# A change to a kernel

A Trainium2 kernel in raw Bass. Each change is traced through the code before it is run; then its result is given, and at the end why.

## The inputs

From the reference program:

~~~python
D_MODEL = 1024
BATCH = 1
SEQ = 1024
DEPTH = 2
GRID_W = 64
CTX_LEN = 256
HEAD_DIM = 64
ROPE_THETA = 10000.0
EPS = 1e-6
ATTN_SCALE = HEAD_DIM ** -0.5
Q_BLOCK = 128
ATT_WIDTH = D_MODEL // 2
ATT_HEADS = ATT_WIDTH // HEAD_DIM
ATT_KV_HEADS = ATT_HEADS // 4
ATT_GROUP = ATT_HEADS // ATT_KV_HEADS
ATT_KV_WIDTH = ATT_KV_HEADS * HEAD_DIM
POOL_WINDOWS = (2, 4, 8, 16)
POOL_WIDTH = D_MODEL // 4
POOL_GROUP_DIM = POOL_WIDTH // len(POOL_WINDOWS)
NA_WIDTH = D_MODEL // 4
NA_HEADS = NA_WIDTH // HEAD_DIM
NA_KH_MAX = 8
NA_KW = 16
MIX_WIDTH = ATT_WIDTH + POOL_WIDTH + NA_WIDTH
IN_SPLITS = (ATT_WIDTH, ATT_KV_WIDTH, ATT_KV_WIDTH, ATT_WIDTH,
             POOL_WIDTH, POOL_WIDTH,
             NA_WIDTH, NA_WIDTH, NA_WIDTH, NA_WIDTH)
IN_OFFSETS = tuple(int(o) for o in np.cumsum((0,) + IN_SPLITS))
IN_WIDTH = IN_OFFSETS[-1]
SPLIT_POINTS = IN_OFFSETS[1:-1]
DEPTH_2 = 1
CHUNK = 64
PLE_DIM = 256
FOX_HEADS = 8
FOX_HEAD_DIM = 64
RWKV_HEADS = 8
DECAY_LORA = 64
def setup_inputs(seed=0):
    out = dict(first_inputs(seed))
    for name, value in second_inputs(seed + 1).items():
        if name != "x":
            out[name + "_2"] = value
    return out
def setup_inputs(seed=0):
    import zlib
    import numpy as np
    out = dict(_drawn_inputs(seed))
    spreads = {}
    factors = {'att_q_gain': 8.0,
     'att_k_gain': 8.0,
     'pool_scale': 3.705,
     'na_q_gain': 8.0,
     'na_k_gain': 8.0,
     'na_rpb': 8.0,
     'k_k_2': 3.84,
     'gn_g_2': 4.255,
     'gn_b_2': 22.029,
     'g_ple_2': 200.0,
     'g_ffn_2': 3.304,
     'conv_b_2': 3.218,
     'p_2': 8.0,
     'w_ple_gate_2': 8.0,
     'w_ple_up_2': 8.0}
    for name, (base, spread) in spreads.items():
        noise = np.random.default_rng([zlib.crc32(name.encode()), seed]).standard_normal(out[name].shape)
        drawn = base * np.exp(spread * noise) if base else spread * noise
        out[name] = __import__('jax').numpy.asarray(drawn.astype(out[name].dtype))
    for name, factor in factors.items():
        out[name] = (out[name] * factor).astype(out[name].dtype)
    return out
~~~

## The kernel

This version passes the check below. Parts that the changes do not touch are left out, as marked.

~~~python
from contextlib import ExitStack
import concourse.bass as bass
import numpy as np
from concourse import mybir
ACT = mybir.ActivationFunctionType
ALU = mybir.AluOpType
AX_X = mybir.AxisListType.X
F32 = mybir.dt.float32
F32R = mybir.dt.float32r
P = 128
D = 1024
KD = D // P
# ... lines 13 to 24 left out
NORM_TILES = 8
# ... lines 26 to 28 left out
CHUNK = 64
# ... lines 30 to 40 left out
def constants():
# ... lines 42 to 80 left out
    spread = np.zeros((2 * NORM_TILES, NORM_TILES, P), np.float32)
    for tile in range(NORM_TILES):
        for h in range(2):
            pick[h * HD:(h + 1) * HD, tile, 2 * tile + h] = 1.0 / HD
            spread[2 * tile + h, tile, h * HD:(h + 1) * HD] = 1.0
    running = np.ones((P, SEQ), np.float32)
    running[:, ::CHUNK] = 0.0
    return {
        "c_minus_row": minus_row, "c_running": running, "c_pick": pick, "c_spread": spread,
# ... lines 90 to 96 left out
        self.eng, self.sem, self.n = eng, sem, 0
# ... lines 98 to 101 left out
class Program:
    def __init__(self, nc, ins, out, stack):
        self.nc, self.ins, self.out, self.stack = nc, ins, out, stack
        self.acc = stack.enter_context(nc.psum_tensor("acc", [P, 2, 3 * BANK], F32))
        self.aux = stack.enter_context(nc.psum_tensor("aux", [P, 2, BANK], F32))
        self.names = 0
        self.semaphores = []
    def sbuf(self, st, name, shape, dtype=F32, side="left"):
        self.names += 1
        return st.enter_context(self.nc.sbuf_tensor(f"{name}_{self.names}", shape, dtype, side=side))
# ... lines 112 to 115 left out
    def pair(self, st, name, shape, side="left"):
        return (self.sbuf(st, name + "_hi", shape, F32R, side), self.sbuf(st, name + "_lo", shape, F32R, side))
    def sem(self, name):
        self.names += 1
        self.semaphores.append(self.nc.alloc_semaphore(f"{name}_{self.names}"))
        return self.semaphores[-1]
# ... lines 122 to 141 left out
    def __init__(self, pg, st, nk, ahead=None):
# ... lines 143 to 155 left out
    def __init__(self, pg, st, nk, tiles, raw=None, side="left", extra=(), parts=None):
        self.pg, self.tiles, self.extra = pg, tiles, extra
# ... lines 158 to 241 left out
def multiply(pg, pe, w, rhs, acc, chunks, nk, acc_ready, acc_free, n, turns=1, maker=None, beside=None):
# ... lines 243 to 304 left out
def gemm_store(pg, w_of, n, rhs, z, chunks, nk=KD, func=None, loads=()):
# ... lines 306 to 335 left out
def gemm_residual(pg, cn, w_of, n, rhs, x, parts, nk, store=None, squares=None, maker_in=None, beside_in=None, x_source=None, ahead=None, following=None, late=False):
# ... lines 337 to 339 left out
    with ExitStack() as st:
# ... lines 341 to 348 left out
        mean_ready, rms_ready, inverted = pg.sem("mean_ready"), pg.sem("rms_ready"), pg.sem("inverted")
# ... lines 350 to 352 left out
        with nc.Block() as block:
# ... lines 354 to 399 left out
            def _(dve):
# ... lines 401 to 431 left out
                elif squares:
# ... lines 433 to 436 left out
                    nc.vector.reciprocal(pg.rstd[:, 0:width // P], pg.rstd[:, 0:width // P]).then_inc(inverted, 1)
                    dve.wait_ge(inverted, 1)
            @block.scalar
            def _(act):
# ... lines 441 to 445 left out
                for t in range(n_here if store is not None or squares else 0):
# ... lines 447 to 453 left out
                    if beside and t >= 2:
                        beside.keep(act, t - 2)
# ... lines 456 to 466 left out
class Norm:
    def __init__(self, pg, cn, x, h, gain, u, rstd_all):
        self.pg, self.cn, self.x, self.h, self.gain, self.u, self.rstd_all = pg, cn, x, h, gain, u, rstd_all
        self.spread = pg.sem("x_spread")
# ... lines 471 to 481 left out
    def tensor(self, pe):
        nc, pg = self.pg.nc, self.pg
        for c in range(2):
# ... lines 485 to 487 left out
            mm.then_inc(self.spread, 1)
    def scalar(self, act):
        nc, pg = self.pg.nc, self.pg
        hi, lo = self.h
        for c in range(2):
            act.wait_ge(self.spread, c + 1)
# ... lines 494 to 516 left out
def part_tiles(pg, tiles, dst, loads=()):
# ... lines 518 to 539 left out
def head_norm(pg, cn, jobs, width, rope):
# ... lines 541 to 544 left out
    with ExitStack() as st:
        sq = pg.sbuf(st, "squares", [P, 2, width])
        pick = pg.sbuf(st, "pick", [P, NORM_TILES, 2 * NORM_TILES])
        spread = pg.sbuf(st, "spread", [2 * NORM_TILES, NORM_TILES, P])
        rstd = pg.sbuf(st, "rstd", [heads, width])
        if rope:
            turned, level = pg.sbuf(st, "turned", [P, SEQ]), pg.sbuf(st, "level", [P, SEQ])
        loaded, sq_ready, sq_used = pg.sem("operands_loaded"), pg.sem("squares_ready"), pg.sem("squares_used")
        rms_ready, inverted, spread_ready, normed = pg.sem("rms_ready"), pg.sem("inverted"), pg.sem("spread_ready"), pg.sem("normed")
        rot_ready, rot_used, level_ready, done = pg.sem("rot_ready"), pg.sem("rot_used"), pg.sem("level_ready"), pg.sem("done")
        with nc.Block() as block:
            @block.sync
            def _(sp):
                sp.dma_start(pick[:], I["c_pick"]).then_inc(loaded, 16)
                sp.dma_start(spread[:], I["c_spread"]).then_inc(loaded, 16)
# ... lines 560 to 568 left out
            def _(pe):
# ... lines 570 to 576 left out
                def spread_row(j):
                    if j == 0:
                        pe.wait_ge(inverted, 1)
                    if j >= 2:
                        pe.wait_ge(normed, j - 1)
                    for c0, cw in chunks:
                        mm = nc.tensor.matmul(pg.acc[:, j % 2, c0:c0 + cw], spread[0:heads, j, :], rstd[:, c0:c0 + cw],
# ... lines 584 to 598 left out
            def _(dve):
                dve.wait_ge(rms_ready, 1)
                nc.vector.reciprocal(rstd[:], rstd[:]).then_inc(inverted, 1)
# ... lines 602 to 606 left out
                def turn(j):
# ... lines 608 to 611 left out
                    nc.vector.tensor_tensor(turned[:], flat(pg.aux[:]), cn["sin"][:], ALU.mult).then_inc(rot_used, 1)
                    dve.wait_ge(rot_used, j + 1)
                    dve.wait_ge(level_ready, j + 1)
                    nc.vector.tensor_tensor(z[:, 0:SEQ], level[:], turned[:], ALU.add).then_inc(done, 1)
# ... lines 616 to 635 left out
def pair_attention(pg, cn, pairs, q_cols, totals, ring, first_idle, beside=None, mask=None, parts=None):
# ... lines 637 to 708 left out
    with ExitStack() as st:
# ... lines 710 to 723 left out
        out_copied, summed, inverted = pg.sem("out_copied"), pg.sem("summed"), pg.sem("inverted")
        spread, divided = pg.sem("spread"), pg.sem("divided")
# ... lines 726 to 743 left out
        with nc.Block() as block:
            @block.tensor
            def _(pe):
# ... lines 747 to 805 left out
                def values(e):
                    p, blk, i, t, q0, qn, skip, masked = exps[e]
                    pe.wait_ge(exp_done, per_exp * (e + 1))
                    if i == 0 and blk >= 2:
                        pe.wait_ge(inverted, 4 * (blk - 1))
# ... lines 811 to 814 left out
                def sums(blk):
                    first, last, p, q0, qn = blocks[blk]
                    pe.wait_ge(out_copied, blk + 1)
# ... lines 818 to 838 left out
            def _(act):
# ... lines 840 to 855 left out
                def copy_out(blk):
                    first, last, p, q0, qn = blocks[blk]
                    act.wait_ge(added, last + 1)
                    nc.scalar.copy(pairs[p].q[:, q0:q0 + qn], outs[blk % 2][:, 0:qn]).then_inc(out_copied, 1)
# ... lines 860 to 881 left out
                for b in part_last:
                    first, last, p, q0, qn = blocks[b]
                    act.wait_ge(divided, b + 1)
                    nc.scalar.copy(parts[0][:, p, q0:q0 + qn], pairs[p].q[:, q0:q0 + qn]).then_inc(part_rounded, 1)
            @block.vector
            def _(dve):
# ... lines 888 to 927 left out
                def invert(blk, piece):
# ... lines 929 to 931 left out
                    if piece == 0 and blk >= 1:
                        dve.wait_ge(divided, blk)
                    nc.vector.reciprocal(inverse[:, cols], outs[blk % 2][:, cols]).then_inc(inverted, 1)
                    if piece == 3:
                        dve.wait_ge(inverted, 4 * blk + 4)
                        out = pairs[p].q[:, q0:q0 + qn]
                        nc.vector.tensor_tensor(out, out, inverse[:, 0:qn], ALU.mult).then_inc(divided, 1)
# ... lines 939 to 950 left out
                dve.wait_ge(divided, len(blocks))
# ... lines 952 to 958 left out
            def _(pool):
# ... lines 960 to 965 left out
                for e in sorted(pool_adds):
# ... lines 967 to 984 left out
                    for b in part_after.get(e, ()):
                        first, last, p, q0, qn = blocks[b]
                        out, hi, lo = (ap[:, q0:q0 + qn] for ap in (pairs[p].q, parts[0][:, p], parts[1][:, p]))
                        pool.wait_ge(divided, b + 1)
# ... lines 989 to 993 left out
def attention_operands(pg, cn, l, mix, na, v_tok, k_twice, k_rest, table, inner, gates_in):
# ... lines 995 to 998 left out
    groups = []
    for t0 in range(0, n_tiles, 4):
        m = min(4, n_tiles - t0)
        groups.append(([mix[:, 5, t * P:(t + 1) * P] for t in range(t0, t0 + m)], v_tok[:, t0:t0 + m, :]))
    for j in range(2):
        for t0 in range(0, n_tiles, 4):
            m = min(4, n_tiles - t0)
            cols = na[:, 4 + j, t0 * P:(t0 + m) * P]
            groups.append(([na[:, 4 + j, t * P:(t + 1) * P] for t in range(t0, t0 + m)], cols.rearrange("p (a n) -> p a n", n=P)))
    with ExitStack() as st:
# ... lines 1009 to 1013 left out
        turned, copied, rounded, rest_cleared = pg.sem("turned"), pg.sem("turn_copied"), pg.sem("keys_rounded"), pg.sem("rest_cleared")
# ... lines 1015 to 1018 left out
        with nc.Block() as block:
# ... lines 1020 to 1029 left out
            def _(pe):
                def turn(g):
                    tiles, dst = groups[g]
# ... lines 1033 to 1036 left out
                    mm.then_inc(turned, 1)
# ... lines 1038 to 1045 left out
                turn(0)
                turn(1)
                keep_busy(pg, pg.acc[:, 0], 16)
                pe.wait_ge(masks_loaded, 32)
                flip_head(0)
                flip_head(1)
                for g in range(2, len(groups)):
                    turn(g)
                    if g in (3, 5):
                        flip_head(g // 2 + 1)
                for i in range(2 if gates else 0):
                    gates.product(pe, i)
                    gates.turn(pe, i)
            @block.gpsimd
            def _(pool):
                for h in range(NA_HEADS):
                    nc.gpsimd.memset(diag[:, h], 0.0).then_inc(cleared, 1)
                for h in range(NA_HEADS):
                    pool.wait_ge(filled, h + 1)
                    if h:
                        pool.wait_ge(inner_made, 4 * h)
                    nc.gpsimd.tensor_copy(inner[:, h], table[:, h, 3:13]).then_inc(inner_made, 1)
                    pool.wait_ge(inner_made, 4 * h + 1)
                    nc.gpsimd.memset(inner[0:64, h, 8:10], -NEG).then_inc(inner_made, 1)
                    nc.gpsimd.memset(inner[64:P, h, 0:1], -NEG).then_inc(inner_made, 1)
                    nc.gpsimd.memset(inner[64:P, h, 9:10], -NEG).then_inc(inner_made, 1)
                pool.wait_ge(inner_made, 4 * NA_HEADS)
            @block.scalar
            def _(act):
                for i in range(2):
                    for half in range(2):
                        h = 2 * i + half
                        act.wait_ge(cleared, h + 1)
                        act.dma_start(diag[64:P, h, 1:16, :], diagonals(h)).then_inc(placed[h], 16)
                        nc.scalar.copy(k_twice[half * HD:(half + 1) * HD, i, :], k[i * HD:(i + 1) * HD]).then_inc(rounded, 1)
                for g, (tiles, dst) in enumerate(groups):
                    act.wait_ge(turned, g + 1)
                    nc.scalar.copy(dst, pg.aux[:, g % 2, 0:len(tiles) * P].rearrange("p (a n) -> p a n", n=P)).then_inc(copied, 1)
                for i in range(2 if gates else 0):
                    gates.keep(act, i)
                act.wait_ge(rounded, 4)
                act.wait_ge(copied, len(groups))
            @block.vector
            def _(dve):
                across = lambda m: m[:].unsqueeze(1).to_broadcast([P, NA_SLOTS, GRID_W])
                nc.vector.memset(full(k_rest[HD:HD + 1]), 1.0).then_inc(rest_cleared, 1)
                dve.wait_ge(masks_loaded, 32)
                nc.vector.tensor_scalar(fill[:], mask[:], 1.0, -NEG, ALU.add, ALU.mult).then_inc(own, 1)
                for i in range(2):
                    dve.wait_ge(rounded, 2 * i + 2)
                    nc.vector.tensor_tensor(k_rest[0:HD, i, :], k[i * HD:(i + 1) * HD], full(k_twice[i * HD:(i + 1) * HD, i, :]),
                                            ALU.subtract).then_inc(rest_parted, 1)
                dve.wait_ge(own, 1)
                for h in range(NA_HEADS):
                    dve.wait_ge(flipped, h + 1)
                    nc.vector.tensor_tensor(table[:, h], pg.acc[:, h % 2, 0:n].rearrange("p (a n) -> p a n", n=GRID_W),
                                            across(mask), ALU.mult).then_inc(masked, 1)
                    dve.wait_ge(masked, h + 1)
                    nc.vector.tensor_tensor(table[:, h], table[:, h], across(fill), ALU.add).then_inc(filled, 1)
                for i in range(2 if gates else 0):
                    gates.add(dve, i)
                if gates:
                    dve.wait_ge(gates.added, 2)
                dve.wait_ge(filled, NA_HEADS)
                dve.wait_ge(rest_parted, 2)
                dve.wait_ge(rest_cleared, 1)
def neighbour_attention(pg, cn, units, v_of, pooling_in, ahead):
    nc = pg.nc
    n = len(units)
    rows = (slice(0, HD), slice(HD, P))
    groups, by_dve, by_act, before = [], [], [], [0]
    for i, (p, qb, pieces, bias, tiles) in enumerate(units):
        for first in (0, 4):
            for hh in range(2):
                if first < len(tiles):
                    groups.append((i, hh, first, min(4, len(tiles) - first)))
                    (by_act if first else by_dve).append(len(groups) - 1)
        before.append(len(groups))
    width = [sum(cw for c0, cw, k0 in u[2]) for u in units]
    local_before = [sum(len(u[2]) > 1 for u in units[:i]) for i in range(n)]
# ... lines 1126 to 1137 stand in the diff
        ahead.begin()
        n_mixed = len(pooling.chunks)
        by_dve += [len(groups) + m for m in range(n_mixed)]
        def wait_copied(eng, count):
            eng.wait_ge(dve_copied, sum(g < count for g in by_dve))
            if any(g < count for g in by_act):
                eng.wait_ge(act_copied, sum(g < count for g in by_act))
        with nc.Block() as block:
            @block.sync
            def _(sp):
                pooling.sync(sp)
                ahead.fetch(sp)
            @block.tensor
            def _(pe):
                def scores(i):
                    q, k, pieces, bias, tiles = units[i]
                    if i == 1:
                        keep_busy(pg, banks[0], 8)
                    if i >= 1:
                        pe.wait_ge(exp_done, 2 * i)
                    for j, (c0, cw, k0) in enumerate(pieces):
                        for hh in range(2):
                            mm = nc.tensor.matmul(pg.acc[:, hh, c0:c0 + cw], q[rows[hh]], k[rows[hh], k0:k0 + cw], start=True, stop=True)
                            if j == max(0, len(pieces) - 2):
                                mm.then_inc(ctx_scored, 1)
                            elif j == len(pieces) - 1:
                                mm.then_inc(scored, 1)
                def turn(i):
                    for t in range(before[i], before[i + 1]):
                        _, hh, first, m = groups[t]
                        pe.wait_ge(exp_done, 2 * i + hh + 1)
                        if t >= 3:
                            wait_copied(pe, t - 2)
                        for j in range(m):
                            mm = nc.tensor.transpose(banks[t % 3][:, j * P:(j + 1) * P], probs[:, i % 2, hh, (first + j) * P:(first + j + 1) * P],
                                                     cn["ident"][:])
                        mm.then_inc(turned, 1)
                def values(i):
                    tiles = units[i][4]
                    wait_copied(pe, before[i + 1])
                    pe.wait_ge(inverted, 2 * i + 2)
                    if i >= 1:
                        pe.wait_ge(out_copied, i)
                    for hh in range(2):
                        nc.tensor.matmul(spread[rows[hh]], inv_sums[:, i % 2, hh:hh + 1].to_broadcast([P, HD]), cn["ident"][:], start=True, stop=True)
                    for j, t in enumerate(tiles):
                        for hh in range(2):
                            mm = nc.tensor.matmul(value[rows[hh]], v_of(i, t, hh), probs_t[:, i % 2, hh, j], start=(j == 0), stop=(j == len(tiles) - 1))
                    mm.then_inc(out_ready, 1)
                for i in range(n + 2):
                    if i < n:
                        scores(i)
                    if i >= 2:
                        values(i - 2)
                    if 1 <= i <= n:
                        turn(i - 1)
                    if i == n:
                        for m in range(n_mixed):
                            t = len(groups) + m
                            wait_copied(pe, t - 2)
                            pooling.mix(pe, m, banks[t % 3]).then_inc(turned, 1)
            @block.vector
            def _(dve):
                def invert(i, hh):
                    dve.wait_ge(exp_done, 2 * i + hh + 1)
                    if i >= 2:
                        dve.wait_ge(out_ready, i - 1)
                    nc.vector.reciprocal(inv_sums[:, i % 2, hh:hh + 1], sums[:, i % 2, hh:hh + 1]).then_inc(inverted, 1)
                def ctx_maximum(i, hh):
                    local = width[i] - CTX
                    dve.wait_ge(ctx_scored, 2 * i + hh + 1)
                    if local == 0:
                        nc.vector.tensor_reduce(neg_max[:, i % 2, hh:hh + 1], pg.acc[:, hh, 0:CTX], AX_X, ALU.min).then_inc(max_ready, 1)
                    else:
                        nc.vector.tensor_reduce(ctx_max[:, i % 2, hh:hh + 1], pg.acc[:, hh, local:width[i]], AX_X, ALU.min).then_inc(ctx_done, 1)
                def maximum(i, hh):
                    local = width[i] - CTX
                    if local:
                        dve.wait_ge(scored, 2 * local_before[i] + hh + 1)
                        dve.wait_ge(ctx_done, 2 * local_before[i] + hh + 1)
                        s = pg.acc[:, hh, 0:local]
                        nc.vector.tensor_tensor_reduce(s, s, units[i][3][hh], 1.0, ctx_max[:, i % 2, hh:hh + 1], ALU.add, ALU.min,
                                                       neg_max[:, i % 2, hh:hh + 1]).then_inc(max_ready, 1)
                def copy(t):
                    i, hh, first, m = groups[t]
                    dve.wait_ge(turned, t + 1)
# ... lines 1224 to 1232 stand in the diff
                            ctx_maximum(i, hh)
# ... lines 1234 to 1248 stand in the diff
                    act.wait_ge(max_ready, 2 * i + hh + 1)
                    if i >= 2:
                        act.wait_ge(turned, before[i - 1])
                        act.wait_ge(inverted, 2 * (i - 2) + hh + 1)
                    nc.scalar.activation(probs[:, i % 2, hh, 0:width[i]], pg.acc[:, hh, 0:width[i]], ACT.Exp,
                                         scale=-1.0, bias=neg_max[:, i % 2, hh:hh + 1], accum_out=sums[:, i % 2, hh:hh + 1]).then_inc(exp_done, 1)
                def copy(t):
                    i, hh, first, m = groups[t]
                    act.wait_ge(turned, t + 1)
                    if i >= 2:
                        act.wait_ge(out_ready, i - 1)
                    nc.scalar.copy(probs_t[:, i % 2, hh, first:first + m], banks[t % 3][:, 0:m * P].rearrange("p (a n) -> p a n", n=P)).then_inc(act_copied, 1)
                for i in range(n + 2):
                    if i < n:
                        exponential(i, 0)
# ... lines 1264 to 1271 stand in the diff
                        for t in range(before[i - 1], before[i]):
                            if t in by_act:
# ... lines 1274 to 1299 stand in the diff
        self.pg, self.cn, self.rows, self.l, self.mod, self.groups, self.slots, self.banks = pg, cn, rows, l, mod, groups, slots, banks
        self.act_c, bias, gain, self.gains = given
        self.bias, self.gain = bias[:, l], gain[:, l]
        self.loaded = [pg.sem("weights_loaded") for _ in slots]
        self.acc_ready, self.copied, self.turned, self.added = pg.sem("mod_ready"), pg.sem("row_copied"), pg.sem("rows_turned"), pg.sem("mod_added")
        self.own = pg.sem("gains_made")
    def fetch(self, queue, i):
        n = len(self.slots)
        if i >= n:
            queue.wait_ge(self.acc_ready, i - n + 1)
        first = 4 * self.groups[i]
        tiles = self.pg.ins["w_mod"][self.l, first:first + 4].rearrange("t p k n -> p t k n")
        queue.dma_start(self.slots[i % n], tiles).then_inc(self.loaded[i % n], 16)
    def product(self, pe, i):
        n = len(self.slots)
        pe.wait_ge(self.loaded[i % n], 16 * (i // n + 1))
        if i >= 2:
            pe.wait_ge(self.added, i - 1)
        for k in range(KD):
            for c in range(4):
                mm = self.pg.nc.tensor.matmul(self.banks[i % 2][32 * c:32 * c + 32, 0:P], self.act_c[:, k, :], self.slots[i % n][:, c, k, :],
                                              start=(k == 0), stop=(k == KD - 1))
        mm.then_inc(self.acc_ready, 1)
    def keep(self, act, i):
        act.wait_ge(self.acc_ready, i + 1)
        self.pg.nc.scalar.copy(self.rows[:, i, :], self.banks[i % 2][:, 0:P]).then_inc(self.copied, 1)
    def turn(self, pe, i):
        pe.wait_ge(self.copied, i + 1)
        self.pg.nc.tensor.transpose(self.banks[i % 2][:, P:2 * P], self.rows[:, i, :], self.cn["ident"][:]).then_inc(self.turned, 1)
    def add(self, dve, i):
        dve.wait_ge(self.turned, i + 1)
        first = 4 * self.groups[i]
        turned = self.banks[i % 2][:, P:2 * P].rearrange("p (c r) -> p c r", r=32)[:, :, 0:2]
        self.pg.nc.vector.tensor_tensor(self.mod[:, first:first + 4, :], turned, self.bias[:, first:first + 4].unsqueeze(2).to_broadcast([P, 4, 2]),
                                        ALU.add).then_inc(self.added, 1)
    def scales(self, dve, after):
        dve.wait_ge(self.added, after)
        step = Counter(dve, self.own)
        for s, g in enumerate(self.gains):
            step.done(self.pg.nc.vector.tensor_scalar(g[:], self.mod[:, KD:2 * KD, s], 1.0, None, ALU.add))
            step.done(self.pg.nc.vector.tensor_tensor(g[:], g[:], self.gain, ALU.mult))
def opening(pg, cn, x, scratch, mod, given, cond, weights):
    nc, I = pg.nc, pg.ins
    act_c, bias, gain, gains = given
    total, squares, _, rstd_all = scratch
    raw, w_hi, w_lo = weights
    small, cond_ready, x_loaded = pg.sem("small_loaded"), pg.sem("cond_ready"), pg.sem("ctx_loaded")
    tile_loaded = [pg.sem("x_loaded") for _ in range(KD)]
    sq_ready, sq_added = pg.sem("squares_ready"), pg.sem("squares_added")
    mean_ready, rms_ready, inverted = pg.sem("mean_ready"), pg.sem("rms_ready"), pg.sem("inverted")
    spread, kept = pg.sem("x_spread"), pg.sem("x_rstd")
    w_loaded, w_rounded, w_parted = pg.sem("first_weights_loaded"), pg.sem("weights_rounded"), pg.sem("weights_parted")
    ones = pg.ones[:].to_broadcast([P, KD * P]).rearrange("p (k n) -> p k n", n=P)
    with ExitStack() as st:
        slots = pg.sbuf(st, "weights", [P, 4, 4, KD, P])
        m = Modulation(pg, cn, pg.sbuf(st, "rows", [P, 4, P]), 0, mod, given, [2, 3, 0, 1], [slots[:, s] for s in range(4)], [pg.acc[:, b, 0:BANK] for b in range(2)])
        with nc.Block() as block:
            @block.sync
            def _(sp):
                sp.dma_start(cond[:, 0], I["c"]).then_inc(small, 16)
                sp.dma_start(cond[:, 1], I["c_ctx"]).then_inc(small, 16)
                for l in range(DEPTH):
                    sp.dma_start(bias[:, l], I["b_mod"][l]).then_inc(small, 16)
                    sp.dma_start(gain[:, l], I["norm_gain"][l]).then_inc(small, 16)
                for k in range(0, KD, 2):
                    sp.dma_start(x[:, k, 0:SEQ], I["x"][:, k]).then_inc(tile_loaded[k], 16)
                for i in (0, 2):
                    m.fetch(sp, i)
                for j in range(2):
                    sp.dma_start(raw[:, j], I["w_in"][0, j]).then_inc(w_loaded, 16)
            @block.scalar
            def _(act):
                act.dma_start(x[:, :, SEQ:TOK], I["ctx"]).then_inc(x_loaded, 16)
                for k in range(1, KD, 2):
                    act.dma_start(x[:, k, 0:SEQ], I["x"][:, k]).then_inc(tile_loaded[k], 16)
                for i in (1, 3):
                    m.fetch(act, i)
                act.wait_ge(small, 16 * (2 + 2 * DEPTH))
                nc.scalar.activation(act_c[:].rearrange("p k (r s) -> p s k r", s=2), cond[:].unsqueeze(3).to_broadcast([P, 2, KD, 16]),
                                     ACT.Silu).then_inc(cond_ready, 1)
# ... lines 1380 to 1387 left out
                for c, (c0, cw) in enumerate(BOTH):
                    act.wait_ge(spread, c + 1)
                    nc.scalar.copy(rstd_all[:, c0:c0 + cw], pg.aux[:, c % 2, 0:cw]).then_inc(kept, 1)
                for i in range(4):
                    m.keep(act, i)
# ... lines 1393 to 1402 left out
            def _(pe):
# ... lines 1404 to 1407 left out
                pe.wait_ge(inverted, 1)
                for c, (c0, cw) in enumerate(BOTH):
# ... lines 1410 to 1414 left out
                    mm.then_inc(spread, 1)
# ... lines 1416 to 1420 left out
            def _(dve):
# ... lines 1422 to 1427 left out
                nc.vector.reciprocal(pg.rstd[:], pg.rstd[:]).then_inc(inverted, 1)
# ... lines 1429 to 1434 left out
                dve.wait_ge(inverted, 1)
class Pooling:
    def __init__(self, pg, st, l, z, out, parts):
        self.pg, self.l, self.z, self.out = pg, l, z, out
# ... lines 1439 to 1451 left out
            self.plan += [("copy", tile, part) for part in range(len(parts))]
# ... lines 1453 to 1502 left out
    def keep(self, dve, m, src):
        tile, c0, cw = self.chunks[m]
        return self.pg.nc.vector.tensor_scalar(self.out[:, tile, c0:c0 + cw], src[:, 0:cw], self.scale[:, tile:tile + 1], None, ALU.mult)
def project(pg, cn, l, x, h, mix, na, pool_z, spare, square_parts, mod, gain_x, gain_c, gates_dram, weights, opened):
# ... lines 1507 to 1520 left out
    units = []
    for j in (0, 1, 2, 3, 4, 6, 7, 8, 9):
        gain = (0 if j < 4 else 1) if j < 6 else (2 if j < 8 else 3)
        units += [(tiles[j][1], c0, cw, gain, j < 5 and c0 < SEQ, chunk_at[j, c]) for c, (c0, cw) in enumerate(tiles[j][2])]
# ... lines 1525 to 1527 left out
    order += [("keep", s) for s in range(n_first)]
    order += [("split", 2), ("load", 4), ("split", 3), ("load", 5)]
    rots = [u for u, unit in enumerate(units) if unit[4]]
    for s in range(n_first, len(chunks)):
        j, c, c0, cw = chunks[s]
        at = s - n_first
        unit = at // 2 if at % 2 == 0 and at // 2 < len(units) else None
# ... lines 1535 to 1539 left out
        order.append(("keep", s))
        if unit is not None:
            order.append(("scale", unit))
            if unit + 1 < len(units):
# ... lines 1544 to 1554 left out
    with ExitStack() as st:
# ... lines 1556 to 1559 left out
        stage, _, cos, sin, rstd, turned, level, free = spare
# ... lines 1561 to 1570 left out
        inverted, normed, rot_ready = pg.sem("inverted"), pg.sem("normed"), pg.sem("rot_ready")
# ... lines 1572 to 1578 left out
        with nc.Block() as block:
            @block.sync
            def _(sp):
# ... lines 1582 to 1591 left out
                for kind, i in order:
# ... lines 1593 to 1595 left out
                    elif kind == "keep" and i in store_of:
# ... lines 1597 to 1602 left out
            def _(pool):
                if opened:
                    pool.sem_inc(parted, 2)
                for kind, i in order:
# ... lines 1607 to 1614 left out
                    elif kind == "square":
                        cw = units[i][2]
                        pool.wait_ge(sq_rounded, i + 1)
                        nc.gpsimd.tensor_tensor(sq_lo[:, 0:cw], square[:, 0:cw], full(sq_hi[:, 0:cw]), ALU.subtract).then_inc(sq_parted, 1)
                    elif kind == "rot":
                        z, c0, cw, gain, rope, s = units[i]
# ... lines 1621 to 1628 left out
            def _(pe):
# ... lines 1630 to 1646 left out
                for kind, i in order:
# ... lines 1648 to 1659 left out
                    elif kind == "mean":
                        z, c0, cw, gain, rope, s = units[i]
# ... lines 1662 to 1668 left out
                    elif kind == "rot":
                        z, c0, cw, gain, rope, s = units[i]
# ... lines 1671 to 1676 left out
            def _(act):
# ... lines 1678 to 1686 left out
                for kind, i in order:
                    if kind == "norm":
                        norm()
                    elif kind == "keep":
# ... lines 1691 to 1700 left out
                    elif kind == "square":
                        z, c0, cw, gain, rope, s = units[i]
# ... lines 1703 to 1709 left out
                    elif kind == "scale":
                        z, c0, cw, gain, rope, s = units[i]
# ... lines 1712 to 1716 left out
            def _(dve):
# ... lines 1718 to 1735 left out
                for kind, i in order:
                    if kind == "norm":
                        norm()
                    elif kind == "scale":
                        z, c0, cw, gain, rope, s = units[i]
# ... lines 1741 to 1746 left out
                        nc.vector.reciprocal(rstd[:, i % 2, 0:cw], rstd[:, i % 2, 0:cw]).then_inc(inverted, 1)
                        dve.wait_ge(inverted, i + 1)
                        stt(z[:, c0:c0 + cw], z[:, c0:c0 + cw], gains[:, gain:gain + 1], rstd[:, i % 2, 0:cw], ALU.mult, ALU.mult).then_inc(normed, 1)
                    elif kind == "rot":
                        z, c0, cw, gain, rope, s = units[i]
                        r = rots.index(i)
                        dve.wait_ge(rot_ready, r + 1)
                        nc.vector.tensor_tensor(turned, pg.aux[:, 1, 0:cw], sin[:, c0:c0 + cw], ALU.mult).then_inc(rot_used, 1)
                        dve.wait_ge(rot_used, r + 1)
                        dve.wait_ge(level_ready, r + 1)
                        nc.vector.tensor_tensor(z[:, c0:c0 + cw], level, turned, ALU.add).then_inc(turned_in, 1)
                dve.wait_ge(turned_in, len(rots))
                dve.wait_ge(normed, len(units))
class Gated:
    def __init__(self, pg, tiles, dst, gate, gates_dram, loads):
        self.pg, self.tiles, self.h, self.gates_dram, self.loads = pg, tiles, dst, gates_dram, loads
# ... lines 1763 to 1856 left out
def mixers(pg, cn, l, mix, na, pool_z, tables, gates_in, early):
# ... lines 1858 to 1875 left out
        pair_attention(pg, cn, [query_pair(p) for p in range(4)], SEQ + q_ctx * P, [by_head(5), total[:]], 4, 12 if last else 4, by_head(4))
    pg.end_section()
    ahead = Ahead(pg, early, KD, weight_tiles(pg.ins["w_out"][l]))
    units = []
    for p in range(NA_HEADS // 2):
        heads = (2 * p, 2 * p + 1)
        ctx_tiles = [SEQ // P + t for t in range(CTX // P)]
        for qb in range(SEQ // P + q_ctx):
            q, k = na[:, p, qb * P:(qb + 1) * P], na[:, 2 + p, :]
            if qb >= SEQ // P:
                units.append((q, k, [(0, CTX, SEQ)], None, ctx_tiles, p))
            elif 2 <= qb < 6:
                k0 = (qb - 2) * P
                units.append((q, k, [(BANK + P, CTX, SEQ), (BANK, P, k0 + BANK), (0, BANK, k0)],
                              [inner[:, h].rearrange("p a n -> p (a n)") for h in heads], [qb - 2 + t for t in range(5)] + ctx_tiles, p))
            else:
                k0 = 0 if qb < 2 else SEQ - BANK
                s0 = {0: 7, 1: 5, 6: 3, 7: 1}[qb]
                units.append((q, k, [(BANK, CTX, SEQ), (0, BANK, k0)], [table[:, h, s0:s0 + 8].rearrange("p a n -> p (a n)") for h in heads],
                              [k0 // P + t for t in range(4)] + ctx_tiles, p))
    neighbour_attention(pg, cn, [u[:5] for u in units],
                        lambda i, t, hh: na[:, 4 + units[i][5], t * P + hh * HD:t * P + (hh + 1) * HD],
# ... lines 1898 to 2082 left out
        pair_attention(pg, cn, [forgetting_pair(p) for p in range(FOX_TILES)], SEQ,
                       [k[:, 0, :].rearrange("p (h n) -> p h n", h=2), total[:]], 3, 24, mask=causal[:, 1, :], parts=parts)
def branches(pg, cn, x, x_store, ahead, names, cols, ops, tail, end_decay, minus_c, drams):
    nc, I = pg.nc, pg.ins
    gates_dram, qk_dram, v_dram, c_dram, bonus_dram = drams
    H = 2 * FOX_TILES
    kinds = [("value", "w_fox", 2 * FOX_TILES + j, 2 * R_TILES + j) for j in range(FOX_TILES)]
# ... lines 2090 to 2098 left out
    order = [("load", 2), ("load", 3), ("norm", 0), ("keep", 0), ("keep", 1), ("split", 2), ("load", 4)]
    order += [("keep", 2), ("keep", 3), ("split", 3), ("load", 5)]
# ... lines 2101 to 2128 left out
    for s in range(n_first, 2 * n):
# ... lines 2130 to 2136 left out
        order.append(("keep", s))
# ... lines 2138 to 2146 left out
    with ExitStack() as st:
# ... lines 2148 to 2176 left out
        turned, turn_copied, spilled = pg.sem("turned"), pg.sem("turn_copied"), pg.sem("spilled")
        sq_ready, mean_ready, rms_ready = pg.sem("squares_ready"), pg.sem("mean_ready"), pg.sem("rms_ready")
        inverted, normed = pg.sem("inverted"), pg.sem("normed")
# ... lines 2180 to 2201 left out
        with nc.Block() as block:
            @block.sync
            def _(sp):
# ... lines 2205 to 2211 left out
                for kind, i in order:
# ... lines 2213 to 2226 left out
                    elif kind == "keep" and i >= slot_of(first_gate, 0):
# ... lines 2228 to 2273 left out
            def _(pe):
# ... lines 2275 to 2300 left out
                for kind, i in order:
# ... lines 2302 to 2311 left out
                    elif kind == "turn":
# ... lines 2313 to 2318 left out
                        mm.then_inc(turned, 1)
# ... lines 2320 to 2368 left out
            def _(act):
# ... lines 2370 to 2380 left out
                for kind, i in order:
                    if kind == "norm":
                        norm()
                    elif kind == "keep":
# ... lines 2385 to 2464 left out
            def _(dve):
                step = Counter(dve, own)
                tt, stt = nc.vector.tensor_tensor, nc.vector.scalar_tensor_tensor
                def keep(i):
                    j, c = divmod(i, 2)
                    name, w, t, region = kinds[j]
                    dst = part(region, c) if name not in ("shifted", "gate") else stage[:, c]
                    if name == "shifted":
                        if shift_index(i) == 0:
                            dve.wait_ge(made, 4)
                        elif c == 0:
                            dve.wait_ge(shifted, shift_index(i))
                    elif name == "gate":
                        if j == first_gate:
                            dve.wait_ge(shifted, 2 * R_ALL)
                        else:
                            dve.wait_ge(gate_stored[c], 16 * (j - first_gate))
                    elif i == 0:
                        dve.wait_ge(x_rstd, 2)
                    dve.wait_ge(acc_ready, i + 1)
                    tt(dst, pg.acc[:, j % 2, c * BANK:(c + 1) * BANK], rstd_of[c], ALU.mult).then_inc(kept, 1)
# ... lines 2486 to 2498 left out
                for kind, i in order:
                    if kind == "norm":
                        norm()
                    elif kind == "keep":
                        keep(i)
                    elif kind == "turn":
                        j, c = divmod(i, 2)
                        dve.wait_ge(turned, i + 1)
                        nc.vector.tensor_copy(part(2 * R_TILES + j, c), extra[c]).then_inc(turn_copied, 1)
                    elif kind == "scale":
# ... lines 2509 to 2511 left out
                        nc.vector.reciprocal(rstd, rstd).then_inc(inverted, 1)
                        dve.wait_ge(inverted, i + 1)
# ... lines 2514 to 2569 left out
def rwkv_scan(pg, cn, ops, end_decay, tail):
# ... lines 2571 to 2610 left out
    with ExitStack() as st:
# ... lines 2612 to 2616 left out
        invs, turned = pg.sbuf(st, "inverse", [P, 2, pairs, 2, CHUNK]), pg.sbuf(st, "g_and_inverse_t", [P, 2, 2, H, CHUNK])
# ... lines 2618 to 2639 left out
        with nc.Block() as block:
# ... lines 2641 to 2644 left out
            def _(pe):
# ... lines 2646 to 2658 left out
                def inner(t, s):
                    c = t % 2
                    dst, out = region[c], half_banks[c]
                    level_t, inv, g_sb, inv_t = levels_t[:, c], invs[:, c], turned[:, c, 0], turned[:, c, 1]
# ... lines 2663 to 2765 left out
            def _(dve):
# ... lines 2767 to 2772 left out
                def inner(t, s):
# ... lines 2774 to 2795 left out
                    else:
                        nc.vector.tensor_copy(turned[:, c, :, pairs:, :].rearrange("p w h n -> p w (h n)"), out[:, 1]).then_inc(used_by_dve, 1)
# ... lines 2798 to 2811 left out
            def _(act):
                def inner(t, s):
# ... lines 2814 to 2826 left out
                    else:
                        nc.scalar.copy(turned[:, c, :, 0:pairs, :].rearrange("p w h n -> p w (h n)"), out[:, 0]).then_inc(used_by_act, 1)
# ... lines 2829 to 2856 left out
def rwkv_finish(pg, cn, z, cols, y, bonus_dram, parts, loads, minus_row, causal, c_parts):
# ... lines 2858 to 2860 left out
    with ExitStack() as st:
# ... lines 2862 to 2870 left out
        var_ready, std_ready, inverted, spread = pg.sem("var_ready"), pg.sem("std_ready"), pg.sem("inverted"), pg.sem("spread")
# ... lines 2872 to 2875 left out
        with nc.Block() as block:
# ... lines 2877 to 2896 left out
            def _(pe):
# ... lines 2898 to 2916 left out
                def spread_rstd(p):
# ... lines 2918 to 2923 left out
                    mm.then_inc(spread, 1)
# ... lines 2925 to 2932 left out
                pe.wait_ge(inverted, 1)
# ... lines 2934 to 2952 left out
            def _(dve):
# ... lines 2954 to 2964 left out
                nc.vector.reciprocal(rstd[:], rstd[:]).then_inc(inverted, 1)
                dve.wait_ge(centred, R_TILES)
                dve.wait_ge(bonus_loaded, 16)
                for p in range(R_TILES):
                    col = lambda name: cols[name][:, p:p + 1]
                    dve.wait_ge(spread, p + 1)
# ... lines 2971 to 2988 left out
        self.pg, self.hi, self.lo, self.sums, self.raws, self.first_made, self.n_clear = pg, hi, lo, sums, raws, first_made, n_clear
# ... lines 2990 to 3064 left out
class SevenNorm:
    def __init__(self, pg, cn, x, operands, gain, kept_sum, first_made):
        self.pg, self.cn, self.x, self.gain, self.kept_sum, self.first_made = pg, cn, x, gain, kept_sum, first_made
        self.hi, self.lo, self.whole = operands
        self.spread, self.scaled, self.rounded = pg.sem("x_spread"), pg.sem("x_scaled"), pg.sem("x_rounded")
# ... lines 3070 to 3081 left out
    def tensor(self, pe):
        nc, pg = self.pg.nc, self.pg
        for c in range(2):
# ... lines 3085 to 3087 left out
            mm.then_inc(self.spread, 1)
# ... lines 3089 to 3107 left out
    def vector(self, dve):
        nc, pg = self.pg.nc, self.pg
        dve.wait_ge(self.spread, 2)
# ... lines 3111 to 3136 left out
class SevenSums:
    def __init__(self, pg, made, banks, held):
        self.pg, self.made, self.banks = pg, made, banks
# ... lines 3140 to 3146 left out
    def keep_first(self, act, i):
# ... lines 3148 to 3150 left out
        self.pg.nc.scalar.copy(self.first, self.banks[0]).then_inc(self.first_kept, 1)
    def step(self, dve, i, o, dst):
# ... lines 3153 to 3155 left out
        bank = self.banks[o]
# ... lines 3157 to 3174 left out
def feed_forward(pg, cn, x, x_dram, g_dram, gain, buffers):
# ... lines 3176 to 3182 left out
    with ExitStack() as st:
# ... lines 3184 to 3205 left out
        banks = [pg.acc[:, b // 3, b % 3 * BANK:(b % 3 + 1) * BANK] for b in range(6)] + [pg.aux[:, 1, :]]
        first_banks = [(banks[2], banks[3]), (banks[4], banks[5])]
# ... lines 3208 to 3210 left out
        post = SevenSums(pg, w.made, banks, [held[:, a, :] for a in range(3)])
# ... lines 3212 to 3218 left out
        mean_ready, rms_ready, inverted = pg.sem("mean_ready"), pg.sem("rms_ready"), pg.sem("inverted")
# ... lines 3220 to 3225 left out
        with nc.Block() as block:
# ... lines 3227 to 3280 left out
            def _(pe):
# ... lines 3282 to 3297 left out
                for i in range(n_pairs):
                    for o in range(SEVEN):
# ... lines 3300 to 3309 left out
                        for j in range(HALF):
                            mm = three(banks[o], o, j, j == 0, j == HALF - 1)
# ... lines 3312 to 3417 left out
            def _(dve):
# ... lines 3419 to 3465 left out
                nc.vector.reciprocal(pg.rstd[:, 0:SEQ // P], pg.rstd[:, 0:SEQ // P]).then_inc(inverted, 1)
                dve.wait_ge(inverted, 1)
# ... lines 3468 to 3472 left out
    pg.c_dram = dram("forget_sums_spill", (2 * FOX_TILES, SEQ))
# ... lines 3474 to 3521 left out
        pg = Program(nc, ins, out, stack)
        cn = {"ident": pg.sbuf(stack, "ident", [P, P])}
        cn["mean"] = pg.sbuf(stack, "mean", [P, 1])
        pg.dense = pg.sbuf(stack, "dense", [P, P])
        cn["eps"] = pg.sbuf(stack, "eps", [P, 1])
        pg.ones = pg.sbuf(stack, "ones", [P, 1])
# ... lines 3528 to 3534 left out
        pg.rstd = pg.sbuf(stack, "rstd_by_token", [P, TOK // P])
# ... lines 3536 to 3563 left out
        after = lambda raw: Ahead(pg, begun, KD, weight_tiles(ins["w_fox"], 2 * FOX_TILES * P), raw, "right", [(cols["g_mix_2"][:], ins["g_mix_2"])])
# ... lines 3565 to 3621 left out
~~~

## The check

Each version is built for the chip and then run in the instruction-level simulator with its race detector on. The run must end, and the outputs must be finite and agree with the reference within bounds. A version can fail by a data race, a semaphore race, a deadlock, NaN or inf, wrong values, a read of memory that it has not written, or a refusal by the build. The simulator fills memory that was never written with NaN and refuses most reads of bytes that still belong to an earlier tile.

## Change 1, to the kernel above

~~~diff
--- before.py
+++ after.py
@@ -1126,12 +1126,12 @@
     with ExitStack() as st:
         probs = pg.sbuf(st, "probs", [P, 2, 2, BANK + P + CTX])
         probs_t = pg.sbuf(st, "probs_t", [P, 2, 2, 7, P])
-        out_parts = pg.sbuf(st, "out_and_inverse", [P, 2, 2, P])
+        inv_rows = pg.sbuf(st, "inverse_rows", [P, 2, P])
         ctx_max, neg_max, sums, inv_sums = (pg.sbuf(st, k, [P, 2, 2]) for k in ("ctx_max", "neg_max", "sums", "inv_sums"))
         banks = [pg.aux[:, 0, :]] + [pg.acc[:, b, 2 * BANK:] for b in range(2)]
         value, spread = pg.aux[:, 1, 0:P], pg.aux[:, 1, P:2 * P]
         ctx_scored, scored, max_ready, exp_done = pg.sem("ctx_scored"), pg.sem("scored"), pg.sem("max_ready"), pg.sem("exp_done")
-        inverted, divided, turned = pg.sem("inverted"), pg.sem("divided"), pg.sem("turned")
+        inverted, rows_copied, turned = pg.sem("inverted"), pg.sem("inverse_rows_copied"), pg.sem("turned")
         dve_copied, act_copied = pg.sem("copied_by_dve"), pg.sem("copied_by_act")
         out_ready, out_copied, ctx_done = pg.sem("out_ready"), pg.sem("out_copied"), pg.sem("ctx_max_done")
         pooling = pooling_in(st)
@@ -1224,9 +1224,12 @@
                     if i >= 2:
                         dve.wait_ge(out_ready, i - 1)
                     nc.vector.tensor_copy(probs_t[:, i % 2, hh, first:first + m], banks[t % 3][:, 0:m * P].rearrange("p (a n) -> p a n", n=P)).then_inc(dve_copied, 1)
-                for i in range(n + 1):
+                def divide(i):
+                    dve.wait_ge(rows_copied, i + 1)
+                    nc.vector.tensor_tensor(units[i][0], value, inv_rows[:, i % 2], ALU.mult).then_inc(out_copied, 1)
+                for i in range(n + 2):
                     for hh in range(2):
-                        if i >= 1:
+                        if 1 <= i <= n:
                             invert(i - 1, hh)
                     for hh in range(2):
                         if i < n:
@@ -1234,15 +1237,18 @@
                     for hh in range(2):
                         if i < n:
                             maximum(i, hh)
-                    if i >= 1:
+                    if 1 <= i <= n:
                         for t in range(before[i - 1], before[i]):
                             if t in by_dve:
                                 copy(t)
-                for m in range(n_mixed):
-                    t = len(groups) + m
-                    dve.wait_ge(turned, t + 1)
-                    pooling.keep(dve, m, banks[t % 3]).then_inc(dve_copied, 1)
+                    for m in range(n_mixed if i == n + 1 else 0):
+                        t = len(groups) + m
+                        dve.wait_ge(turned, t + 1)
+                        pooling.keep(dve, m, banks[t % 3]).then_inc(dve_copied, 1)
+                    if i >= 2:
+                        divide(i - 2)
                 dve.wait_ge(dve_copied, len(by_dve))
+                dve.wait_ge(out_copied, n)
             @block.scalar
             def _(act):
                 def exponential(i, hh):
@@ -1264,8 +1270,8 @@
                     if i >= 2:
                         act.wait_ge(out_ready, i - 1)
                         if i >= 4:
-                            act.wait_ge(divided, i - 3)
-                        nc.scalar.copy(out_parts[:, i % 2], pg.aux[:, 1, 0:2 * P].rearrange("p (a n) -> p a n", n=P)).then_inc(out_copied, 1)
+                            act.wait_ge(out_copied, i - 3)
+                        nc.scalar.copy(inv_rows[:, i % 2], spread).then_inc(rows_copied, 1)
                     if i < n:
                         exponential(i, 1)
                     if 1 <= i <= n:
@@ -1274,26 +1280,18 @@
                                 copy(t)
                     if i in (3, 4):
                         ahead.high(act, i - 3)
-                act.wait_ge(out_copied, n)
+                act.wait_ge(rows_copied, n)
                 act.wait_ge(ahead.rounded, 2)
             @block.gpsimd
             def _(pool):
                 pooling.begin(pool)
                 steps, last_step = len(pooling.plan), n - 3
-                def divide(i):
-                    pool.wait_ge(out_copied, i + 1)
-                    nc.gpsimd.tensor_tensor(units[i][0], out_parts[:, i % 2, 0], out_parts[:, i % 2, 1], ALU.mult).then_inc(divided, 1)
-                    pool.wait_ge(divided, i + 1)
                 for i in range(n):
-                    if i >= 3:
-                        divide(i - 3)
                     if i < last_step:
                         pool.wait_ge(exp_done, 2 * i + 2)
                         pooling.advance(pool, i * steps // last_step, (i + 1) * steps // last_step)
                     elif i < last_step + 2:
                         ahead.low(pool, i - last_step)
-                for i in range(n - 3, n):
-                    divide(i)
                 pool.wait_ge(ahead.parted, 2)
 class Modulation:
     def __init__(self, pg, cn, rows, l, mod, given, groups, slots, banks):
~~~

### Trace

1. The diff, hunk by hunk.
 - Hunk 1: SBUF `out_parts` [P,2,2,P] becomes `inv_rows` [P,2,P]. Semaphore `divided` becomes `rows_copied`; `out_copied` keeps its name.
 - Hunk 2 (DVE): adds `divide(i)`, which reads PSUM `value` and `inv_rows[:, i % 2]`, writes `units[i][0]` and increments `out_copied`. The loop runs to n+1; the pooling keeps move into trip n+1.
 - Hunk 3 (ACT): the slot wait uses `out_copied`; the copy takes only `spread` and increments `rows_copied`.
 - Hunk 4: ACT's last wait but one changes name. The Pool loses `divide`, its waits on `out_copied` and `divided`, and its tail loop.

2. Space and names. `out_parts` took 2·2·128·4 = 2048 bytes per partition; `inv_rows` takes 1024, so space shrinks. In the printed body of `neighbour_attention`, the lines that used `out_parts` and `divided` are exactly those the hunks replace. The other `divided` in `pair_attention` is its own local. No stale name remains.

3. Operand legality. `nc.vector.tensor_tensor(units[i][0], value, inv_rows[:, i % 2], ALU.mult)` has [P,128] operands: `value` is `pg.aux[:, 1, 0:P]`, and q is `na[:, p, qb*P:(qb+1)*P]`. There is one PSUM input and one SBUF input. The Trainium skill's PSUM page allows one tensor input from PSUM on VectorE, and only a second would read as zeros. The SBUF output has no PSUM write rule to meet. All three start at partition 0. ACT reading `spread` from PSUM into SBUF is legal too.

4. Are the bytes of `inv_rows` the right ones? ACT trip i waits `out_ready` for i-1, which is complete when `values(i-2)` ends, and writes slot i%2. For unit u = i-2 the slot is u%2. DVE `divide(u)` waits `rows_copied` for u+1 and reads slot u%2. Trip 2 writes unit 0 into slot 0 and `divide(0)` waits for 1; trip 3 writes unit 1 into slot 1 and `divide(1)` waits for 2. Every slot is written before its first read. Slot reuse: at ACT trip 4, unit 2 goes into slot 0, last read by `divide(0)`; the wait is `out_copied` >= 1, made by `divide(0)`. In the last trip, n+1, unit n-1 waits for n-2, which is `divide(n-3)`, the previous user of that slot. The count is exact.

5. Does DVE read `value` before PE has finished it? `divide` has no direct wait on `out_ready`. It waits `rows_copied`, whose u+1st increment follows ACT's wait on `out_ready` u+1, and that sits on the last `value` matmul. Matmuls complete in program order, so the earlier `spread` and `value` matmuls are finished. The chain orders it.

6. Bank `aux[:, 1]` is now touched by PE, ACT and DVE. The Trainium skill's PSUM page says that any two of these engines on one bank and quadrant at once collide, even two readers on disjoint columns.
 - ACT against DVE, same unit: `dve.wait_ge(rows_copied, i + 1)` puts DVE after the copy.
 - DVE `divide(u)` against ACT's copy for u+1: that copy needs `out_ready` u+2, hence `values(u+1)`, which first executes `pe.wait_ge(out_copied, u + 1)`, met only by `divide(u)`.
 - PE against both: the same wait holds back the `spread` matmul of `values(u+1)`. Because `divide(u)` itself followed the row copy of u, one wait covers both readers.
 Other DVE and ACT copies use `banks`, that is `aux[:, 0]` and the third bank of each `acc` half. Scores stop at column 896. None shares `aux[:, 1]`.

7. Does the output overwrite a q still needed? `scores(u)` reads it on PE long before `values(u)`, whose completion `divide(u)` follows. Each unit has its own (p, qb) slice; k lies in `na[:, 2 + p]` and v in `na[:, 4 + p]`. No later unit reads it.

8. Can the engines lock? A middle trip, i = 5.
 - DVE does `invert(4)`, the context maxima and maxima of 5, the copies of unit 4, then `divide(3)`.
 - ACT does `exponential(5, 0)`, waits `out_ready` 4 and `out_copied` 2, copies the row of 3, does `exponential(5, 1)`, then its copies of unit 4.
 - PE does `scores(5)`, `values(3)`, `turn(4)`.
 `values(3)` needs copies of unit 3 (DVE and ACT trip 4), `inverted` 8 (DVE trip 4) and `out_copied` 3, which is `divide(2)` at the end of DVE trip 4. `divide(3)` needs ACT's row copy, which needs `exponential(5, 0)`; that needs `max_ready` 11, already issued by DVE earlier in the same trip. DVE's copies of unit 4 need `turn(4)` on PE, which precedes nothing that awaits `divide(3)`; the first PE wait for `divide(3)` is in `values(4)`, trip 6. `scores(6)` needs both exponentials of 5, which do not depend on `divide(3)`. All arrows point backwards.

9. First trips. DVE trip 0 has only maxima; trip 1 adds `invert(0)` and copies; trip 2 ends in `divide(0)`. PE `values(0)` has no `out_copied` wait, and `values(1)` in PE trip 3 needs 1, supplied by DVE trip 2. ACT trip 2 copies row 0 without a slot wait. Nothing is circular.

10. The tail is the likeliest place for a cycle, since the keeps come before the last divide. PE trip n: `values(n-2)`, `turn(n-1)`, then all mixes; trip n+1: `values(n-1)`. DVE trip n ends in `divide(n-2)`, whose row comes from ACT trip n after `values(n-2)`. Then DVE trip n+1 does the keeps. Mix m waits for copies of every group below t-2, so m = 3 needs keep 0, which DVE can reach after `divide(n-2)`. No keep needs `divide(n-1)`. After the mixes PE runs `values(n-1)`, whose `out_copied` n-1 came from `divide(n-2)`; ACT trip n+1 copies the row and `divide(n-1)` runs. Had the keeps followed that divide, PE would stall in mix 3; as placed, it does not. The order of `dve_copied` increments also remains that of `by_dve`.

11. Semaphore writers. `out_copied` has DVE alone, `rows_copied` ACT alone; each rises by one in queue order to n. DVE ends with `dve.wait_ge(out_copied, n)`, so the q slices are finished before the block ends. ACT's last wait but one is on `rows_copied` n.

12. Removed Pool work. `pool.wait_ge(out_copied, i + 1)` guarded only `divide`'s operands, and `divided` fed only ACT's slot wait, now replaced. `pooling.advance` keeps its `exp_done` waits, `ahead.low` its place and the final `parted` wait. The bodies of `advance`, `low` and `mix` are left out; no printed line shows them relying on the removed waits.

13. Values. q becomes `value` times the broadcast inverse, the product that the Pool formed before, with one copy fewer. No change beyond rounding is expected.

14. Weighing. No fault stands. The riskiest new access is DVE reading `value` in the bank from which ACT reads `spread`; `dve.wait_ge(rows_copied, i + 1)` closes it on one side and PE's `out_copied` wait on the other. The tail order survives as well. The forecast is a pass, with the unprinted pooling and ahead bodies as the remaining doubt.

Verdict before the run: it passes the check (chance of passing: 93 in 100).

### Result

The version passed the check. It also gave the right result on a Trainium2 chip.

## Why change 1 passed

A near version deadlocked:

~~~text
DeadlockException: Deadlock detected!
simulate(): machine quiescent with 12 timeline(s) still parked — deadlock:
  Core 0: DVE waits for ACT, ACT waits for PE, PE waits for DVE.
  The program has branches, so an instruction said to be still to come may never run.
  Core 0: DVE is stuck at I-7570 (TensorTensor, kernel.py:1229): inverse_rows_copied_190 (Sem105) is 19 and must be >= 20. ACT I-7892 (TensorCopy, kernel.py:1274) would add 1, but comes 1 instruction after I-7891, where ACT is stuck.
[cut]
~~~

From that version to this one:

~~~diff
--- before.py
+++ after.py
@@ -1242,10 +1242,10 @@
                             if t in by_dve:
                                 copy(t)
+                    for m in range(n_mixed if i == n + 1 else 0):
+                        t = len(groups) + m
+                        dve.wait_ge(turned, t + 1)
+                        pooling.keep(dve, m, banks[t % 3]).then_inc(dve_copied, 1)
                     if i >= 2:
                         divide(i - 2)
-                for m in range(n_mixed):
-                    t = len(groups) + m
-                    dve.wait_ge(turned, t + 1)
-                    pooling.keep(dve, m, banks[t % 3]).then_inc(dve_copied, 1)
                 dve.wait_ge(dve_copied, len(by_dve))
                 dve.wait_ge(out_copied, n)
~~~

The easiest place to break is the tail of the DVE loop. In trip n the PE issues every `pooling.mix`, and `values(n-1)` comes only in trip n+1. Each mix first runs `wait_copied(pe, t - 2)`. For m = 3 that covers group `len(groups)`, which is keep 0, a DVE increment of `dve_copied`. `divide(n-1)` needs the last `rows_copied`, which ACT gives only after the `out_ready` of `values(n-1)`. So every keep that a later mix awaits must precede the last divide on DVE's in-order queue. `for m in range(n_mixed if i == n + 1 else 0):`, placed above `divide(i - 2)`, ensures that.

The near version differs only in running the keeps after the loop. Its message has DVE parked on `inverse_rows_copied` at 19, needing 20: `divide(19)`, likely the last unit. The ACT copy that would add 1 sits behind a stuck wait, likely `out_ready`, and PE waits for DVE, likely inside a mix on `dve_copied`. The ordering rule comes from the code; the message shows the cycle.

Elsewhere, ACT's `act.wait_ge(out_ready, i - 1)`, DVE's `dve.wait_ge(rows_copied, i + 1)` and PE's `pe.wait_ge(out_copied, i)` together keep ACT, DVE and PE from meeting in the bank of `value` and `spread`, as the Trainium skill's PSUM page demands.

The trace in hindsight. The forecast was right. Step 10 decided it: it named mix 3 needing keep 0 and said that the opposite order would stall PE, which fits the near version's run. Step 8 is false in "which precedes nothing that awaits `divide(3)`": `turn(4)` in PE trip 5 precedes `values(4)` in trip 6, which waits for `out_copied` 4, made by `divide(3)`. What holds is that `turn(4)` itself does not depend on `divide(3)`, so the conclusion stands. Step 1 numbers four hunks where the diff has five: its hunk 2 joins the second and third. Step 12 is false in "`divided` fed only ACT's slot wait": the Pool's own `pool.wait_ge(divided, i + 1)` read it too, but that line is removed as well, so nothing hangs on it. The other recounted numbers agree. Step 12 rested on left-out bodies of `pooling.advance`, `ahead.low` and `pooling.mix`; the simulator pass and the right result on the chip settle that doubt for this version.

To carry over. When work that waits on a later stage moves onto an engine's in-order queue, check in the last trips that everything the earlier stage still needs from that engine is issued before the moved wait.
